# A change to a kernel

A Trainium2 kernel in Tile for eight cores. Each change is traced through the code before it is run; then its result is given, and at the end why.

## The inputs

From the reference program:

~~~python
D_MODEL = 1024
BATCH = 1
SEQ = 512
DEPTH = 1
HEAD_DIM = 64
N_FOX_HEADS = 8
N_DIL_HEADS = 8
FOX_WIDTH = N_FOX_HEADS * HEAD_DIM
DIL_WIDTH = N_DIL_HEADS * HEAD_DIM
MIX_WIDTH = FOX_WIDTH + DIL_WIDTH
IN_WIDTH = 3 * FOX_WIDTH + N_FOX_HEADS + 3 * DIL_WIDTH
DILATION_PATTERNS = ((128, 1), (512, 4), (2048, 16))
Q_BLOCK = 128
RMS_EPS = 1e-6
NEG_INF = -1e30
PEER_HEADS = 8
PEER_NKEYS = 128
PEER_EXPERTS = PEER_NKEYS * PEER_NKEYS
PEER_TOPK = 16
PEER_QDIM = 256
PEER_HALF = PEER_QDIM // 2
PEER_CHUNK = 128
kernel_name = "hybrid_fox_dilated_peer_block"
_drawn_inputs = setup_float32
def setup_float32(seed: int = 0) -> dict:
    key = jax.random.key(0)
    ks = jax.random.split(key, 14)
    f32 = jnp.float32
    sd = D_MODEL ** -0.5
    x = jax.random.normal(ks[0], (BATCH, SEQ, D_MODEL), f32)
    norm1_g = 1.0 + 0.05 * jax.random.normal(ks[1], (DEPTH, D_MODEL), f32)
    w_in = jnp.concatenate([
        sd * jax.random.normal(ks[2], (DEPTH, D_MODEL, 3 * FOX_WIDTH), f32),
        0.1 * sd * jax.random.normal(ks[3], (DEPTH, D_MODEL, N_FOX_HEADS), f32),
        sd * jax.random.normal(ks[4], (DEPTH, D_MODEL, 3 * DIL_WIDTH), f32),
    ], axis=-1)
    b_forget = 3.0 + 0.1 * jax.random.normal(ks[5], (DEPTH, N_FOX_HEADS), f32)
    w_out = MIX_WIDTH ** -0.5 * jax.random.normal(ks[6], (DEPTH, MIX_WIDTH, D_MODEL), f32)
    norm2_g = 1.0 + 0.05 * jax.random.normal(ks[7], (DEPTH, D_MODEL), f32)
    peer_wq = sd * jax.random.normal(ks[8], (DEPTH, D_MODEL, PEER_HEADS * PEER_QDIM), f32)
    peer_subkeys = PEER_HALF ** -0.5 * jax.random.normal(ks[9], (DEPTH, PEER_HEADS, 2, PEER_NKEYS, PEER_HALF), f32)
    peer_u = sd * jax.random.normal(ks[10], (DEPTH, PEER_EXPERTS, D_MODEL), f32)
    peer_v = (PEER_HEADS ** -0.5) * jax.random.normal(ks[11], (DEPTH, PEER_EXPERTS, D_MODEL), f32)
    normf_g = 1.0 + 0.05 * jax.random.normal(ks[12], (D_MODEL,), f32)
    return {"x": x, "norm1_g": norm1_g, "w_in": w_in, "b_forget": b_forget, "w_out": w_out,
            "norm2_g": norm2_g, "peer_wq": peer_wq, "peer_subkeys": peer_subkeys,
            "peer_u": peer_u, "peer_v": peer_v, "normf_g": normf_g}
def setup_float32(seed=0):
    import zlib
    import numpy as np
    out = dict(_drawn_inputs(seed))
    spreads = {}
    factors = {'b_forget': 23.76}
    for name, (base, spread) in spreads.items():
        noise = np.random.default_rng([zlib.crc32(name.encode()), seed]).standard_normal(out[name].shape)
        drawn = base * np.exp(spread * noise) if base else spread * noise
        out[name] = __import__('jax').numpy.asarray(drawn.astype(out[name].dtype))
    for name, factor in factors.items():
        out[name] = (out[name] * factor).astype(out[name].dtype)
    return out
def setup_inputs():
    return {k: jnp.asarray(v).astype(jnp.bfloat16) for k, v in setup_float32(0).items()}
~~~

## The kernel

This version passes the check below. Parts that the changes do not touch are left out, as marked.

~~~python
import contextlib
import numpy as np
import ml_dtypes
from concourse import bass, mybir
F32 = mybir.dt.float32
BF = mybir.dt.bfloat16
U32 = mybir.dt.uint32
ALU = mybir.AluOpType
ACTF = mybir.ActivationFunctionType
AX = mybir.AxisListType
GROUPS = [list(range(8))]
ALL = ("core_a", "core_b", "hbm")
EPS = 1e-6
BIG = 1e30
def input_shard_spec():
    return {
        "b_forget": (None, ALL),
        "peer_wq": (None, None, ALL),
        "peer_subkeys": (None, ALL, None, None, None),
        "peer_u": (None, ALL, None),
        "peer_v": (None, ALL, None),
    }
def _dil_tables():
    dist = 384 + np.arange(128)[:, None] - np.arange(512)[None, :]
    mult = ((dist <= 128).astype(np.int32) + (dist % 4 == 0) + (dist % 16 == 0)) * (dist >= 0)
    out = np.empty((8, 128, 512), np.float32)
    for h in range(8):
        bias = np.log(np.maximum(mult, 1)) - 2.0 ** (-(h + 1)) * dist
        out[h] = -np.where(mult > 0, bias, -BIG)
    return out.reshape(8 * 128, 512)
def kernel(tc, ins, outs):
# ... lines 32 to 36 left out
    iot8 = np.tile(np.repeat(np.arange(128), 8), (128, 1))
    sel32 = (np.arange(128)[:, None] % 32 == np.arange(128)[None, :] % 32)
# ... lines 39 to 41 left out
    cf = np.tile(np.arange(128), (128, 2)).astype(np.uint32).view(np.float32)
# ... lines 43 to 52 left out
    with tc.sbuf_pool(name="const", bufs=1) as cp, tc.sbuf_pool(name="big", bufs=1) as bp, \
# ... lines 54 to 57 left out
        xs = [ov.tile([128, 2, 1024], BF, name=f"x_sb{h}", offset=32768 + 4096 * h) for h in range(2)]
        cbf_sb = cp.tile([128, 512], BF, name="cbf_sb")
        def load_x(t):
            nc.sync.dma_start(out=xs[t // 2][:, t % 2, :], in_=x[128 * t:128 * (t + 1), :])
# ... lines 62 to 66 left out
        grows = cp.tile([8, 128], BF, name="grows")
        nc.gpsimd.dma_start(out=grows[0:8, :], in_=ins["norm1_g"][0].rearrange("(o p) -> o p", p=128))
        g2row = cp.tile([1, 1024], BF, name="g2row")
        nc.gpsimd.dma_start(out=g2row[:], in_=ins["norm2_g"][0:1, :])
        g2p = cp.tile([1, 1024], BF, name="g2p")
# ... lines 72 to 74 left out
        bfor_b = cp.tile([128, 1], BF, name="bfor_b")
        nc.gpsimd.dma_start(out=bfor_b[:], in_=ins["b_forget"][0:1, :].broadcast_to([128, 1]))
        bfor = cp.tile([128, 1], F32, name="bfor")
        nc.gpsimd.tensor_copy(bfor[:], bfor_b[:])
        sel32 = cp.tile([128, 128], F32, name="sel32")
        nc.gpsimd.tensor_copy(sel32[:], cbf_sb[:, 384:512])
        w_sb = ov.tile([128, 8, 385], BF, name="w_sb", offset=57344)
        def load_w(i, c0, n):
            nc.sync.dma_start(out=w_sb[:, :, i:i + n],
                              in_=w_in[:, bass.ds(sp * n + c0, n)].rearrange("(o p) c -> p o c", p=128))
# ... lines 85 to 91 left out
        dil_sb = cp.tile([128, 512], F32, name="dil_sb")
        nc.sync.dma_start(out=dil_sb[:], in_=c_dil[bass.ds(sp * 128, 128), :])
        wo_sb = ov.tile([128, 8, 1024], BF, name="wo_sb", offset=98304)
        nc.sync.dma_start(out=wo_sb[0:64], in_=w_out[0:512, :].rearrange("(r p) d -> p r d", p=64))
        nc.sync.dma_start(out=wo_sb[64:128], in_=w_out[512:1024, :].rearrange("(r p) d -> p r d", p=64))
        xos = [bp.tile([32, 1024], BF, name=f"xo_sb{h}") for h in range(2)]
# ... lines 98 to 100 left out
        u_sb = [ov.tile([128, 16, 256], BF, name=f"u_sb{b}", offset=8192 * b) for b in range(4)]
        wq_sb = bp.tile([128, 8, 256], BF, name="wq_sb")
        sk_sb = bp.tile([128, 2, 128], BF, name="sk_sb")
        cf_sb = cp.tile([128, 256], F32, name="cf_sb")
        iotau_sb = cf_sb[:].bitcast(U32).rearrange("p (a b) -> p a b", a=2)
        gfb = cp.tile([16, 1024], BF, name="gfb")
        iota_sb = cp.tile([128, 128, 8], BF, name="iota_sb")
        def load_u(lo, hi, hold=None):
            for b in range(lo, hi):
                if hold is not None:
                    nc.gpsimd.tensor_copy(u_sb[b // 2][0:1, 8 * (b % 2), 0:1], hold)
                for g in range(4):
                    nc.sync.dma_start(out=u_sb[b // 2][32 * g:32 * g + 32, 8 * (b % 2):8 * (b % 2) + 8, :],
                                      in_=u_loc[256 * b:256 * (b + 1), 256 * g:256 * g + 256].rearrange(
                                          "(e j) w -> j e w", j=32))
        epsc = cp.tile([128, 1], F32, name="epsc")
        nc.vector.memset(epsc[:], EPS)
        warm = cp.tile([128, 512], BF, name="warm")
        nc.vector.memset(warm[:], 0.0)
        def warm_up(n, after=None):
            wps = psa.tile([128, 512], F32, name="wps", tag="psa")
            for _ in range(n):
                with (tc.issue_after(after.ins) if after is not None else contextlib.nullcontext()):
                    last = nc.tensor.matmul(wps[:], lhsT=warm[:, 0:128], rhs=warm[:], start=True, stop=True)
            return last
        warm_up(9)
        def pin(after):
            return tc.issue_after(after.ins) if after is not None else contextlib.nullcontext()
        def rms_rstd(dst, ssq, n):
            nc.scalar.activation(dst, ssq, ACTF.Ln, bias=epsc[0:n, :], scale=1.0 / 1024)
            nc.scalar.activation(dst, dst, ACTF.Exp, scale=-0.5)
        def norm1(h):
            xn = ov.tile([128, 2, 1024], BF, name=f"xn{h}", offset=40960 + 4096 * h)
            tps = [(psb if h and d else psa).tile([128, 4, 2, 128], BF, name="tp", tag="psb" if h and d else "psa")
                   for d in range(2)]
            for tl in range(2):
                xt = xs[h][:, tl, :]
                junk = ov.tile([128, 1024], BF, name="junk", offset=65536 + 2048 * (2 * h + tl))
                ss = cp.tile([128, 2], F32, name=f"ss{h}{tl}")
                rstd = cp.tile([128, 1], F32, name=f"rstd{h}{tl}")
# ... lines 141 to 150 left out
        def evac_g(dst, ps, d, act):
            if act:
                return nc.scalar.activation(dst, ps, ACTF.Copy, scale=gT[:, d:d + 1])
            else:
                return nc.vector.tensor_scalar(out=dst, in0=ps, scalar1=gT[:, d:d + 1], scalar2=None, op0=ALU.mult)
        xnTs = [ov.tile([128, 8, 256], BF, name=f"xnT{h}", offset=49152 + 4096 * h) for h in range(2)]
        def evac1(h, tps):
            for d in range(8):
                evac_g(xnTs[h][:, d, :], tps[d // 4][:, d % 4].rearrange("p t c -> p (t c)"), d, d // 4)
        qTs = [bp.tile([128, 256], BF, name=f"qT{h}") for h in range(2)]
        kTs = [bp.tile([128, 256], BF, name=f"kT{h}") for h in range(2)]
        def proj_qk(h, i, dst, after=None):
            ps = psb.tile([128, 256], F32, name="ps_qk", tag="psb")
            with pin(after):
                for d in range(8):
                    nc.tensor.matmul(ps[:], lhsT=w_sb[:, d, 128 * i:128 * i + 128], rhs=xnTs[h][:, d, :],
                                     start=(d == 0), stop=(d == 7))
            if h == 1:
                nc.scalar.activation(dst[:], ps[:], ACTF.Copy, scale=-0.125 if i == 0 else 1.0)
            elif i == 0:
                nc.vector.tensor_scalar(out=dst[:], in0=ps[:], scalar1=-0.125, scalar2=None, op0=ALU.mult)
            else:
                nc.vector.tensor_copy(dst[:], ps[:])
        cb = cp.tile([128, 512], F32, name="cb")
        def forget(h, after=None):
            z_ps = (psa if h else psu).tile([128, 256], F32, name="z_ps", tag="psa" if h else "psu")
# ... lines 177 to 179 left out
            az = wp.tile([128, 256], F32, name="az", bufs=1)
            zm = wp.tile([128, 256], F32, name="zm", bufs=1)
# ... lines 182 to 190 left out
        vaug = bp.tile([128, 4, 2, 65], BF, name="vaug")
        nc.gpsimd.memset(vaug[:, :, :, 64:65], 1.0)
        def proj_v(ts, pool, tag, copy, after=None):
            n = len(ts)
            v_ps = pool.tile([128, n, 128], F32, name="v_ps", tag=tag)
            with pin(after):
                for k, t in enumerate(ts):
                    for d in range(8):
                        last = nc.tensor.matmul(v_ps[:, k, :], lhsT=xnTs[t // 2][:, d, 128 * (t % 2):128 * (t % 2) + 128],
                                                rhs=w_sb[:, d, 256:384], start=(d == 0), stop=(d == 7))
            copy(vaug[:, ts[0]:ts[0] + n, :, 0:64], v_ps[:].rearrange("p t (a b) -> p t a b", a=2))
            return last
        def scores(qb, hd, after=None):
            W = 128 * (qb + 1)
            pr = slice(64 * hd, 64 * hd + 64)
            s_ps = psa.tile([128, 512], F32, name="s_ps", tag="psa")
# ... lines 207 to 216 left out
        os_ = [bp.tile([128, 2, 128], BF, name=f"o_sb{h}") for h in range(2)]
        lastexp = [None]
        lastred = [None]
        def att_p(qb, hd, s_ps, after=None, afterv=None):
            W = 128 * (qb + 1)
            s_sb = wp.tile([128, 512], F32, name="s_sb", bufs=3)
            nm = wp.tile([128, 1], F32, name="nm", bufs=4)
            bias = cb[:, 0:W] if hd == 0 else dil_sb[:, 512 - W:512]
            with pin(afterv):
                lastred[0] = nc.vector.tensor_tensor_reduce(out=s_sb[:, 0:W], in0=s_ps[:, 0:W], in1=bias, scale=1.0, scalar=3e38,
                                               op0=ALU.add, op1=ALU.min, accum_out=nm[:])
            p_sb = wp.tile([128, 512], BF, name="p_sb", bufs=4)
            with pin(after):
                lastexp[0] = nc.scalar.activation(p_sb[:, 0:W], s_sb[:, 0:W], ACTF.Exp, bias=nm[:], scale=-1.0)
            return p_sb
        def att_t(qb, p_sb, after=None, afterc=None):
            W = 128 * (qb + 1)
            pt_ps = pst.tile([128, 512], BF, name="pt_ps", tag="pst")
            with pin(after):
                for kb in range(qb + 1):
                    last = nc.tensor.transpose(pt_ps[:, 128 * kb:128 * kb + 128], p_sb[:, 128 * kb:128 * kb + 128],
                                               ident)
            pT = wp.tile([128, 512], BF, name="pT", bufs=3)
            with pin(afterc):
                nc.vector.tensor_copy(pT[:, 0:W], pt_ps[:, 0:W])
            return pT, last
        def att_o(qb, hd, pT, o_ps, after=None):
            with pin(after):
                for kb in range(qb + 1):
                    last = nc.tensor.matmul(o_ps[:, qb % 2, hd, :], lhsT=pT[:, 128 * kb:128 * kb + 128],
                                            rhs=vaug[:, kb, hd, :], start=(kb == 0), stop=(kb == qb))
            return last
        def att_z(h, o_ps, after=None):
            rz = wp.tile([128, 2, 2, 1], F32, name="rz", bufs=2)
            with pin(after):
                nc.vector.reciprocal(rz[:], o_ps[:, :, :, 64:65])
            return nc.vector.tensor_tensor(out=os_[h][:].rearrange("p t (a b) -> p t a b", a=2), in0=o_ps[:, :, :, 0:64],
                                    in1=rz[:].broadcast_to([128, 2, 2, 64]), op=ALU.mult)
        mxs = [ov.tile([16, 8, 2, 128], BF, name=f"mx{h}", offset=40960 + 4096 * h) for h in range(2)]
        xgs = [ov.tile([128, 2, 1024], BF, name=f"xg{h}", offset=49152 + 4096 * h) for h in range(2)]
        hs = [bp.tile([128, 256], F32, name=f"h_sb{h}") for h in range(2)]
        xn2s = [bp.tile([32, 1024], BF, name=f"xn2{h}") for h in range(2)]
        def e1(h):
            mx = mxs[h]
            with tc.collective(replica_groups=GROUPS, shared_outs=[mx[:]], sems=1, stream=f"e1{h}") as cc:
                inc = cc.remote_dma_broadcast_einops(mx[:], os_[h][:], remote_sem=cc.sems[0],
                                                     rearrange="R (S p) t h -> S p R t h")
                cc.wait_inc(cc.sems[0], inc, acquire=[mx[:]])
        lastmt = [None]
        def mix_t(h, after=None):
            mt_ps = pst.tile([128, 8, 2, 16], BF, name="mt_ps", tag="pst")
            with pin(after):
                for r in range(8):
                    for t in range(2):
                        last = nc.tensor.transpose(mt_ps[:, r, t, :], mxs[h][:, r, t, :], ident[0:16, 0:16])
            mT = bp.tile([128, 8, 32], BF, name=f"mT{h}")
            lastmt[0] = (nc.scalar.copy if h else nc.vector.tensor_copy)(mT[:], mt_ps[:].rearrange("p r t q -> p r (t q)"))
            return mT, last
        def out_proj(h, mT, after=None):
            hp = [psb.tile([128, 256], F32, name="h_ps", tag="psb") for n in range(2)]
            with pin(after):
                for c in range(4):
                    nc.tensor.matmul(hp[c // 2][32 * c:32 * c + 32, :], lhsT=ident[0:32, 0:32],
                                     rhs=xos[h][:, 256 * c:256 * c + 256], start=True, stop=False)
                for r in range(8):
                    for c in range(4):
                        lastp = nc.tensor.matmul(hp[c // 2][32 * c:32 * c + 32, :], lhsT=mT[:, r, :],
                                                 rhs=wo_sb[:, r, 256 * c:256 * c + 256], start=False, stop=(r == 7))
            return hp, lastp
        def norm2(h, hp, lastp, later=None, afterv=None):
            junk2 = wp.tile([128, 256], BF, name="junk2", bufs=1)
            sq = cp.tile([128, 1], F32, name=f"sq{h}")
# ... lines 289 to 291 left out
            sq_ps = pst.tile([128, 1], F32, name="sq_ps", tag="pst")
            if later:
                lastp = later(lastp)
            with tc.issue_after(lastp.ins):
                lastp = nc.tensor.matmul(sq_ps[:], lhsT=sel32[:], rhs=sq[:], start=True, stop=True)
            rstd2 = cp.tile([128, 1], F32, name=f"rstd2{h}")
            rms_rstd(rstd2[:], sq_ps[:], 128)
            for c in range(4):
# ... lines 300 to 302 left out
                if c > 1:
                    aft1 = nc.scalar.activation(dst, src, ACTF.Copy, scale=rstd2[pr, :])
                else:
                    with pin(afterv):
                        aft0 = nc.vector.tensor_scalar(out=dst, in0=src, scalar1=rstd2[pr, :],
                                                       scalar2=None, op0=ALU.mult)
            return lastp, aft0, aft1
        lasth = [None]
        def keep_h(h, hp, aft):
            with tc.issue_after(aft.ins):
                nc.scalar.copy(hs[h][0:64, :], hp[0][0:64, :])
                lasth[0] = nc.scalar.copy(hs[h][64:128, :], hp[1][64:128, :])
        def e2(h):
            xg = xgs[h]
            with tc.collective(replica_groups=GROUPS, shared_outs=[xg[:]], sems=1, stream=f"e2{h}") as cc:
                inc = cc.remote_dma_broadcast_einops(xg[:], xn2s[h][:], remote_sem=cc.sems[0],
                                                     repeat="R (t p) d -> S (R p) t d", sizes={"t": 2})
                cc.wait_inc(cc.sems[0], inc, acquire=[xg[:]])
        xTs = [bp.tile([128, 8, 256], BF, name=f"xT{h}") for h in range(2)]
        lastev = [None, None]
        def tok_t(h, after=None):
            with pin(after):
                for dd in range(4):
                    pool, tag = (psb, "psb") if (dd > 1) != (h == 1) else (psa, "psa")
                    tp = pool.tile([128, 2, 2, 128], BF, name="tp", tag=tag)
                    for e in range(2):
                        d = 2 * dd + e
                        for t in range(2):
                            last = nc.tensor.transpose(tp[:, e, t, :], xgs[h][:, t, 128 * d:128 * d + 128], ident)
                    for e in range(2):
                        d = 2 * dd + e
                        lastev[dd % 2] = evac_g(xTs[h][:, d, :], tp[:, e].rearrange("p t c -> p (t c)"), d + 8, dd % 2)
            return last
        uT = ov.tile([128, 16, 4, 128, 2], BF, name="uT", offset=65536)
        def u_block(i, after=None):
            with pin(after):
                src = u_sb[i // 4][:, 4 * (i % 4):4 * (i % 4) + 4, :].rearrange("p e w -> p (e w)").bitcast(U32)
                dst = uT[:, i].rearrange("p c e b -> p (c e b)").bitcast(U32)
                last = nc.vector.transpose(out=dst.rearrange("p (c e k) -> p e c k", c=4, e=4),
                                    in_=src.rearrange("p (e c k) -> p e c k", e=4, c=4))
            return last
        tps = norm1(0)
        tps1 = norm1(1)
        gps = pst.tile([128, 8], BF, name="gps", tag="pst")
        nc.tensor.transpose(gps[:], grows[:], ident[0:8, 0:8])
        gT = cp.tile([128, 16], F32, name="gT")
        nc.vector.tensor_copy(gT[:, 0:8], gps[:])
# ... lines 350 to 355 left out
        forget(0)
        proj_v([0, 1], psb, "psb", nc.vector.tensor_copy)
        o_a = psu.tile([128, 2, 2, 65], F32, name="o_ps", tag="psu")
        for hd in (1, 0):
            pt_ps = pst.tile([128, 3, 128], BF, name="pt_ps", tag="pst")
            pT = wp.tile([128, 512], BF, name="pT", bufs=3)
            for k in range(2):
                s_ps = sa[k] if hd else scores(1 - k, 0)[0]
                p_sb = att_p(1 - k, hd, s_ps)
                for kb in range(2 - k):
                    lastpt = nc.tensor.transpose(pt_ps[:, 2 * k + kb, :], p_sb[:, 128 * kb:128 * kb + 128], ident)
            nc.vector.tensor_copy(pT[:, 0:384], pt_ps[:].rearrange("p a b -> p (a b)"))
            att_o(1, hd, pT[:, 0:256], o_a)
# ... lines 369 to 372 left out
        sA, last = scores(3, 1)
        sB, last = scores(2, 1, last)
# ... lines 375 to 377 left out
        for g in range(4):
            nc.sync.dma_start(out=wq_sb[32 * g:32 * g + 32].rearrange("j (c b) k -> j c (b k)", b=2),
                              in_=wq_loc[256 * g:256 * g + 256, :].rearrange("(c j b) k -> j c (b k)", c=4, b=2))
        load_u(1, 2, os_[0][0:1, 0, 0:1])
        o_b = psu.tile([128, 2, 2, 65], F32, name="o_ps", tag="psu")
        mT, last = mix_t(0, last)
        pA = att_p(3, 1, sA, None, lastmt[0])
        pB = att_p(2, 1, sB)
        last = proj_v([2], psa, "psa", nc.scalar.copy, last)
        hp, last = out_proj(0, mT, last)
        last = proj_v([3], psa, "psa", nc.scalar.copy, last)
        sC, last = scores(3, 0, last)
        ha = norm2(0, hp, last)
        gps2 = pst.tile([128, 8], F32, name="gps2", tag="pst")
        last = ha[0]
        for d in range(8):
            with pin(last):
                last = nc.tensor.matmul(gps2[:, d:d + 1], lhsT=g2p[:, 128 * d:128 * d + 128], rhs=ident[0:1, 0:1],
                                        start=True, stop=True)
        nc.scalar.copy(gT[:, 8:16], gps2[:])
        sD, last = scores(2, 0, last)
        pC = att_p(3, 0, sC, ha[2])
        pD = att_p(2, 0, sD)
        keep_h(0, hp, lastexp[0])
        tA, last = att_t(3, pA, last)
        tB, last = att_t(2, pB, last)
        last = warm_up(2, last)
        tC, last = att_t(3, pC, last)
        last = att_o(3, 1, tA, o_b, last)
        last = att_o(2, 1, tB, o_b, last)
        tD, last = att_t(2, pD, last)
        last = att_o(3, 0, tC, o_b, last)
        last = lasta = att_o(2, 0, tD, o_b, last)
        e2(0)
        nc.gpsimd.tensor_copy(sk_sb[0:1, 0, 0:1], xn2s[0][0:1, 1023:1024])
        nc.sync.dma_start(out=sk_sb[:], in_=sk_loc.rearrange("h k d -> k h d"))
        nc.gpsimd.tensor_copy(cf_sb[0:1, 0:1], xn2s[0][0:1, 1023:1024])
        nc.sync.dma_start(out=cf_sb[:], in_=c_f[:, :])
        load_u(2, 3, xn2s[0][0:1, 1023:1024])
        v_sb = [ov.tile([128, 4, 1024], BF, name=f"v_sb{b}", offset=8192 * b) for b in range(4)]
        def load_v(b):
            nc.gpsimd.tensor_copy(v_sb[b][0:1, 0, 0:1], xTs[1][0:1, 0, 0:1] if b < 2 else rts[1][0:1, 1, 47:48])
            nc.sync.dma_start(out=v_sb[b][:], in_=v_loc[512 * b:512 * (b + 1), :].rearrange("(i p) d -> p i d", p=128))
        rects = [(0, 1, 16), (1, 1, 8), (2, 2, 5), (4, 4, 3), (8, 8, 1)]
        NC_ = sum(n * b for _, n, b in rects)
        rrs = []
        rts = []
        def route_q(half, q2, p, after=None, ds=range(8), ps=None):
            pool, tag = (pst, "pst") if p else (psu, "psu") if half else (psa, "psa")
            if ps is None:
                ps = pool.tile([128, 256], F32, name="ps_q2", tag=tag)
            with pin(after):
                for d in ds:
                    last = nc.tensor.matmul(ps[:], lhsT=wq_sb[:, d, 128 * p:128 * p + 128], rhs=xTs[half][:, d, :],
                                            start=(d == 0), stop=(d == 7))
            if 7 not in ds:
                return last, ps
            nc.scalar.copy(q2[:, p, :], ps[:])
            return last
        def route_s(half, q2, after):
            s_ps = pst.tile([128, 2, 2, 128], F32, name="sc_ps", tag="pst")
            with pin(after):
                for t in range(2):
                    for p in range(2):
                        last = nc.tensor.matmul(s_ps[:, t, p, :], lhsT=q2[:, p, 128 * t:128 * t + 128],
                                                rhs=skT[:, p, :], start=True, stop=True)
            return s_ps, last
        def route(half, s_ps, after=None, aftere=None, afterx=None, fill=None):
            vals = bp.tile([128, 2, 2, 16], F32, name="vals", bufs=2)
            for t in range(2):
                pk = wp.tile([128, 2, 128], F32, name="pk")
# ... lines 449 to 452 left out
                for p in range(2):
                    with pin(afterx if t and p else None):
                        nc.vector.max(out=vals[:, t, p, 0:8], in_=pk[:, p, :])
                    pk2 = wp.tile([128, 128], F32, name="pk2")
# ... lines 457 to 459 left out
            idx = bp.tile([128, 2, 2, 16], U32, name="idx", bufs=2)
# ... lines 461 to 469 left out
            dv = bp.tile([128, 2, 2, 16], F32, name="dv", bufs=2)
            nc.vector.tensor_tensor(out=dv[:], in0=vals[:], in1=vals[:, :, :, 0:1].broadcast_to([128, 2, 2, 16]),
                                    op=ALU.subtract)
            nc.vector.tensor_scalar(out=dv[:, :, 0, :], in0=dv[:, :, 0, :], scalar1=-0.015625, scalar2=None,
                                    op0=ALU.add)
            cd = bp.tile([128, 2, NC_], F32, name="cd", bufs=2)
            ci = bp.tile([128, 2, NC_], U32, name="ci", bufs=2)
            o = 0
            for a0, n, b in rects:
                src_a = dv[:, :, 0, a0:a0 + n].unsqueeze(3).broadcast_to([128, 2, n, b])
                src_b = dv[:, :, 1, 0:b].unsqueeze(2).broadcast_to([128, 2, n, b])
                ia = idx[:, :, 0, a0:a0 + n].unsqueeze(3).broadcast_to([128, 2, n, b])
                ib = idx[:, :, 1, 0:b].unsqueeze(2).broadcast_to([128, 2, n, b])
                dsti = slice(o, o + n * b)
                nc.vector.tensor_tensor(out=cd[:, :, dsti].rearrange("p t (a b) -> p t a b", a=n), in0=src_a,
# ... lines 485 to 490 left out
            top = bp.tile([128, 2, 16], F32, name="top", bufs=2)
# ... lines 492 to 494 left out
            for t in range(2):
                with pin(after):
                    nc.vector.max(out=top[:, t, 0:8], in_=cd[:, t, :])
                cd2 = wp.tile([128, NC_], F32, name="cd2")
# ... lines 499 to 501 left out
            ge = bp.tile([128, 2, 16], F32, name="ge", bufs=2)
            gz = bp.tile([128, 2], F32, name="gz", bufs=2)
            with pin(aftere):
                lastg = nc.scalar.activation(ge[:], top[:], ACTF.Exp)
            ids = bp.tile([128, 2, 2, 16], U32, name="ids", bufs=2)
            nc.vector.tensor_scalar(out=ids[:, 0], in0=top[:].bitcast(U32), scalar1=7, scalar2=127,
# ... lines 508 to 510 left out
            rt = bp.tile([128, 2, 48], BF, name="rt", bufs=2)
            nc.vector.tensor_copy(rt[:, :, 0:32].rearrange("p t (j k) -> p j t k", j=2), ids[:])
            rts.append(rt)
            if half == 0:
                route_z(0, ge, gz, rt)
            else:
                later.append(lambda: route_z(1, ge, gz, rt))
            return lastg, lastt
        later = []
        def route_z(half, ge, gz, rt):
            nc.vector.tensor_reduce(out=gz[:], in_=ge[:], axis=AX.X, op=ALU.add)
            nc.vector.reciprocal(gz[:], gz[:])
            nc.vector.tensor_tensor(out=rt[:, :, 32:48], in0=ge[:], in1=gz[:].unsqueeze(2).broadcast_to([128, 2, 16]),
                                    op=ALU.mult)
            rr = bp.tile([16, 8, 2, 48], BF, name="rr", bufs=2)
            with tc.collective(replica_groups=GROUPS, shared_outs=[rr[:]], sems=1, stream=f"e3{half}") as cc:
                inc = cc.remote_dma_broadcast_einops(rr[:], rt[:], remote_sem=cc.sems[0],
                                                     rearrange="R (S q) t f -> S q R t f")
                cc.wait_inc(cc.sems[0], inc, acquire=[rr[:]])
            rrs.append(rr)
        aTs = [ov.tile([128, 16, 256], BF, name=f"aT{h}", offset=32768 + 8192 * h) for h in range(2)]
        def hid_mm(h, i, after=None):
            pool, tag = (psb, "psb") if (h, i) == (0, 6) else (psa, "psa")
            ps = pool.tile([128, 2, 256], F32, name="hid_ps", tag=tag)
            with pin(after):
                for e in range(2):
                    for d in range(8):
                        last = nc.tensor.matmul(ps[:, e, :], lhsT=uT[:, i + e, d // 2, :, d % 2], rhs=xTs[h][:, d, :],
                                                start=(d == 0), stop=(d == 7))
            return ps, last
        def hid_g(h, i, ps, after=None):
            with pin(after):
                return nc.scalar.activation(aTs[h][:, i:i + 2, :], ps[:], ACTF.Gelu)
        def hid(h, i, after=None, afterg=None):
            ps, last = hid_mm(h, i, after)
            return last, hid_g(h, i, ps, afterg)
        grs = []
        ros = []
        def gates_ro(half, after):
            rr = rrs[half]
            ro_ps = pst.tile([128, 3, 2, 16], BF, name="ro_ps", tag="pst")
            rc = bp.tile([16, 2, 3, 8, 16], BF, name="rc", bufs=2)
            with pin(after):
                for t in range(2):
                    nc.gpsimd.tensor_copy(rc[:, t].rearrange("q j r k -> q r j k"),
                                          rr[:, :, t, :].rearrange("q r (j k) -> q r j k", j=3))
                    for j in range(3):
                        last = nc.tensor.transpose(ro_ps[:, j, t, :], rc[:, t, j].rearrange("q r k -> q (r k)"),
                                                   ident[0:16, 0:16])
            ro = bp.tile([128, 3, 32], BF, name="ro", bufs=2)
            nc.scalar.copy(ro[:], ro_ps[:].rearrange("p j t q -> p j (t q)"))
            ros.append(ro)
            return last
        def gates(half, after=None, mid=None):
            ro = ros[half]
            lastv = []
            gT_sb = ov.tile([128, 8, 16, 32], BF, name="gT_sb", offset=49152 + 8192 * half)
            for q in range(4):
                oh = wp.tile([128, 2, 128, 8], BF, name="oh", bufs=3)
                def bc(j):
                    return ro[:, j, 8 * q:8 * q + 8].unsqueeze(1).broadcast_to([128, 128, 8])
                with pin(after):
                    nc.vector.tensor_tensor(out=oh[:, 0], in0=iota_sb[:], in1=bc(0), op=ALU.is_equal)
                    nc.vector.tensor_tensor(out=oh[:, 1], in0=iota_sb[:], in1=bc(1), op=ALU.is_equal)
                lastv.append(nc.vector.tensor_tensor(out=oh[:, 1], in0=oh[:, 1], in1=bc(2), op=ALU.mult))
                if mid and q == 1:
                    mid()
                for g in range(2):
                    g_ps = psb.tile([128, 4, 128], F32, name="g_ps", tag="psb")
                    for tt in range(4):
                        t = 4 * g + tt
                        nc.tensor.matmul(g_ps[:, tt, :], lhsT=oh[:, 1, :, t], rhs=oh[:, 0, :, t],
                                         start=True, stop=True)
                    t0 = 8 * q + 4 * g
                    nc.any.tensor_copy(gT_sb[:, :, :, t0:t0 + 4].rearrange("p s i t -> p t (s i)"), g_ps[:])
            gr = ov.tile([128, 8, 16, 32], BF, name="gr", offset=98304 + 8192 * half)
            with tc.collective(replica_groups=GROUPS, shared_outs=[gr[:]], sems=1, stream=f"e4{half}") as cc:
                inc = cc.remote_dma_broadcast_einops(gr[:], gT_sb[:], remote_sem=cc.sems[0],
                                                     rearrange="R p S i t -> S p R i t")
                cc.wait_inc(cc.sems[0], inc, acquire=[gr[:]])
            grs.append(gr)
            return lastv
        zb = att_z(1, o_b)
        e1(1)
        load_u(3, 6, os_[1][0:1, 0, 0:1])
        last = tok_t(0, lasta)
        ul = lastev[0]
        for i in range(2):
            ul = u_block(i, ul)
        skT = bp.tile([128, 2, 128], BF, name="skT")
        skp = pst.tile([128, 2, 128], BF, name="skp", tag="pst")
        for p in range(2):
            with pin(last):
                last = nc.tensor.transpose(skp[:, p, :], sk_sb[:, p, :], ident)
        with pin(ul):
            ul = nc.vector.tensor_copy(skT[:], skp[:])
        for i in range(2, 6):
            ul = u_block(i, ul)
        q2a = bp.tile([128, 2, 256], BF, name="q2", bufs=2)
        last = route_q(0, q2a, 0, last)
        mT, last = mix_t(1, last)
        last, q2p = route_q(0, q2a, 1, last, range(4))
        hp, last = out_proj(1, mT, last)
        h0 = []
        def fill0(after):
            after = route_q(0, q2a, 1, after, range(4, 8), q2p)
            return after
        hb = norm2(1, hp, last, fill0, ul)
        keep_h(1, hp, hb[2])
        e2(1)
        nc.gpsimd.tensor_copy(iota_sb[0:1, 0, 0:1], xn2s[1][0:1, 1023:1024])
        nc.sync.dma_start(out=iota_sb[:], in_=c_iota[:, :].rearrange("p (c t) -> p c t", t=8))
        nc.sync.dma_start(out=gfb[:], in_=ins["normf_g"][:].unsqueeze(0).broadcast_to([16, 1024]))
        load_u(6, 8, xn2s[1][0:1, 1023:1024])
        sc, last = route_s(0, q2a, hb[0])
        h0, last = hid_mm(0, 0, last)
        h1, last = hid_mm(0, 2, last)
        last = tok_t(1, last)
        gl = hid_g(0, 0, h0, lasth[0])
        gl = hid_g(0, 2, h1, gl)
        q2b = bp.tile([128, 2, 256], BF, name="q2", bufs=2)
        last = route_q(1, q2b, 0, last)
        last = route_q(1, q2b, 1, last)
        last, gl = hid(0, 4, last, gl)
        gea, rtt = route(0, sc, ul, gl, lastev[0], (6, 8))
        sc, last = route_s(1, q2b, last)
        ul = rtt
        for i in range(10, 16):
            ul = u_block(i, ul)
        for k in range(3, 8):
            last, gl = hid(0, 2 * k, last, gea)
            if k == 7:
                last = gates_ro(0, last)
        last, gl = hid(1, 0, last, gl)
        gea, rtt = route(1, sc, ul, gl)
        gates(0, rtt, later[0])
        for b in range(4):
            load_v(b)
        for k in range(1, 8):
            h, lastg = hid(1, 2 * k, last, gea)
            last = h
            if k == 3:
                last = gates_ro(1, h)
                lastv = gates(1)
        h16 = ov.tile([16, 4, 1024], F32, name="h16", offset=49152)
        for t in range(4):
            for c in range(4):
                p0 = 32 * c + 16 * (t % 2)
                nc.sync.dma_start(out=h16[:, t, 256 * c:256 * c + 256], in_=hs[t // 2][p0:p0 + 16, :])
        for half in range(2):
            with pin(lastv[1 + 2 * half]):
                for i in range(16):
                    a = aTs[half][:, i, :].rearrange("p (t s q) -> p t s q", t=2, s=8)
                    nc.vector.tensor_tensor(out=a, in0=a,
                                            in1=grs[half][:, :, i, :].rearrange("p s (t q) -> p t s q", t=2),
                                            op=ALU.mult)
        with tc.issue_after(lastg.ins):
            nc.scalar.preload_act_table_set("natural_log_exp_and_others")
        cuts = [[0, 512, 1024]] * 3 + [[0, 512, 896, 1024]]
        pes = [ov.tile([128, 1024], BF, name=f"pe_sb{t}", offset=65536 + 8192 * t) for t in range(4)]
        rss = [ov.tile([128, 1024], BF, name=f"rs{t}", offset=67584 + 8192 * t) for t in range(4)]
        hfs = [ov.tile([16, 1024], F32, name=f"hf{t}", offset=98304 + 8192 * (t % 2)) for t in range(4)]
        hgs = [ov.tile([16, 1024], F32, name=f"hg{t}", offset=102400 + 8192 * (t % 2)) for t in range(4)]
        ssfs = [cp.tile([16, 3], F32, name=f"ssf{t}") for t in range(4)]
        def expert_out(t, n, after=None):
            cs = slice(cuts[t][n], cuts[t][n + 1])
            w = cs.stop - cs.start
            ps = psa.tile([128, 512], F32, name="pe_ps", tag="psa")
            with pin(after):
                for i in range(16):
                    last = nc.tensor.matmul(ps[:, 0:w], lhsT=aTs[t // 2][:, i, 128 * (t % 2):128 * (t % 2) + 128],
                                            rhs=v_sb[i // 4][:, i % 4, cs], start=(i == 0), stop=(i == 15))
            nc.scalar.copy(pes[t][:, cs], ps[:, 0:w])
            with tc.collective(replica_groups=GROUPS, shared_outs=[rss[t][:, cs]], sems=1, stream=f"e5{t}{n}") as cc:
                inc = cc.remote_dma_broadcast_einops(rss[t][:, cs], pes[t][:, cs], remote_sem=cc.sems[0],
                                                     rearrange="R (S p) d -> S (R p) d")
                cc.wait_inc(cc.sems[0], inc, acquire=[rss[t][:, cs]])
            return last
        def residual(t, n, after):
            cs = slice(cuts[t][n], cuts[t][n + 1])
            w = cs.stop - cs.start
            pool, tag = (pst, "pst") if n == 1 else (psu, "psu")
            rd = pool.tile([128, 512], F32, name="rd_ps", tag=tag)
            with pin(after):
                last = nc.tensor.matmul(rd[0:16, 0:w], lhsT=sel32[0:16, 0:16], rhs=h16[:, t, cs], start=True, stop=False)
            return rd, last
        bsums = [cp.tile([16, 1], F32, name=f"bsum{t}") for t in range(4)]
        def mean_in(t):
            if len(cuts[t]) == 4:
                nc.vector.tensor_tensor(out=ssfs[t][:, 0:1], in0=ssfs[t][:, 0:1], in1=ssfs[t][:, 1:2], op=ALU.add)
            return nc.vector.tensor_scalar(out=bsums[t][:], in0=ssfs[t][:, 0:1], scalar1=1.0 / 1024, scalar2=EPS,
                                           op0=ALU.mult, op1=ALU.add)
        def reduce_in(t, n, after, rd=None):
            cs = slice(cuts[t][n], cuts[t][n + 1])
            w = cs.stop - cs.start
            jf = wp.tile([16, 512], BF, name="jf")
            if rd is not None:
                with pin(after):
                    last = nc.tensor.matmul(rd[0:16, 0:w], lhsT=sel_sb[:, 0:16], rhs=rss[t][:, cs], start=False,
                                            stop=True)
                nc.scalar.activation(jf[:, 0:w], rd[0:16, 0:w], ACTF.Square, accum_out=ssfs[t][:, n:n + 1])
                if n == 1:
                    after = mean_in(t)
                with (pin(after) if n == 1 else contextlib.nullcontext()):
                    nc.vector.tensor_tensor(out=hgs[t][:, cs], in0=rd[0:16, 0:w], in1=gfb[:, cs], op=ALU.mult)
                return last
            rd = psb.tile([128, 512], F32, name="rd_ps", tag="psb")
            q = w // 4
            with pin(after):
                for c in range(4):
                    last = nc.tensor.matmul(rd[32 * c:32 * c + 32, 0:q], lhsT=sel_sb[:, 0:32],
                                            rhs=rss[t][:, cs.start + q * c:cs.start + q * c + q], start=True, stop=True)
            for c in range(4):
                cc_ = slice(cs.start + q * c, cs.start + q * c + q)
                nc.vector.tensor_tensor(out=hfs[t][:, cc_], in0=rd[32 * c:32 * c + 16, 0:q], in1=h16[:, t, cc_],
                                        op=ALU.add)
            nc.scalar.activation(jf[:, 0:w], hfs[t][:, cs], ACTF.Square, accum_out=ssfs[t][:, n:n + 1])
            nc.vector.tensor_tensor(out=hgs[t][:, cs], in0=hfs[t][:, cs], in1=gfb[:, cs], op=ALU.mult)
            return last
        def finish_tile(t):
            rf = wp.tile([16, 1], F32, name="rf")
            n = len(cuts[t]) - 2
            if n == 1:
                mean_in(t)
# ... lines 735 to 737 left out
            of = ov.tile([16, 1024], BF, name="of", offset=69632 + 8192 * t)
            nc.vector.tensor_scalar(out=of[:, 0:640], in0=hgs[t][:, 0:640], scalar1=rf[:], scalar2=None, op0=ALU.mult)
            nc.scalar.activation(of[:, 640:1024], hgs[t][:, 640:1024], ACTF.Copy, scale=rf[:])
            og = ov.tile([128, 1024], BF, name="og", offset=71680 + 8192 * t)
            with tc.collective(replica_groups=GROUPS, shared_outs=[og[:]], sems=1, stream=f"e6{t}") as cc:
                inc = cc.remote_dma_broadcast_einops(og[:], of[:], remote_sem=cc.sems[0],
                                                     repeat="R p d -> S (R p) d")
                cc.wait_inc(cc.sems[0], inc, acquire=[og[:]])
            nc.sync.dma_start(out=out[0, 128 * t:128 * t + 128, :], in_=og[:])
        for t in range(4):
            last = expert_out(t, 0)
            if t:
                last = reduce_in(t - 1, 0, last)
                last = reduce_in(t - 1, 1, last)
                finish_tile(t - 1)
            last = expert_out(t, 1)
        last = reduce_in(3, 0, last)
        last = expert_out(3, 2, last)
        rd2, last = residual(3, 2, last)
        rd1, last = residual(3, 1, last)
        last = reduce_in(3, 1, last, rd1)
# ... lines 759 to 761 left out
~~~

## The check

Each version is built for the chip and then run in the instruction-level simulator with its race detector on. The run must end, and the outputs must be finite and agree with the reference within bounds. A version can fail by a data race, a semaphore race, a deadlock, NaN or inf, wrong values, a read of memory that it has not written, or a refusal by the build. The simulator fills memory that was never written with NaN and refuses most reads of bytes that still belong to an earlier tile. Tile gives a tile its slot at its first write; tiles of one tag take their slots in the order in which the code first writes them, while other ready work may be reordered; a deadlock over slots is found when the kernel is built.

## Change 1, to the kernel above

~~~diff
--- before.py
+++ after.py
@@ -561,35 +561,45 @@
             nc.scalar.copy(ro[:], ro_ps[:].rearrange("p j t q -> p j (t q)"))
             ros.append(ro)
             return last
-        def gates(half, after=None, mid=None):
+        gTs = []
+        def gates_oh(half, q, after=None):
             ro = ros[half]
-            lastv = []
-            gT_sb = ov.tile([128, 8, 16, 32], BF, name="gT_sb", offset=49152 + 8192 * half)
-            for q in range(4):
-                oh = wp.tile([128, 2, 128, 8], BF, name="oh", bufs=3)
-                def bc(j):
-                    return ro[:, j, 8 * q:8 * q + 8].unsqueeze(1).broadcast_to([128, 128, 8])
+            oh = wp.tile([128, 2, 128, 8], BF, name="oh", bufs=3)
+            def bc(j):
+                return ro[:, j, 8 * q:8 * q + 8].unsqueeze(1).broadcast_to([128, 128, 8])
+            with pin(after):
+                nc.vector.tensor_tensor(out=oh[:, 0], in0=iota_sb[:], in1=bc(0), op=ALU.is_equal)
+                nc.vector.tensor_tensor(out=oh[:, 1], in0=iota_sb[:], in1=bc(1), op=ALU.is_equal)
+            return oh, nc.vector.tensor_tensor(out=oh[:, 1], in0=oh[:, 1], in1=bc(2), op=ALU.mult)
+        def gates_mm(half, q, oh, after=None):
+            if q == 0:
+                gTs.append(ov.tile([128, 8, 16, 32], BF, name=f"gT_sb{half}", offset=49152 + 8192 * half))
+            for g in range(2):
+                g_ps = psb.tile([128, 4, 128], F32, name="g_ps", tag="psb")
                 with pin(after):
-                    nc.vector.tensor_tensor(out=oh[:, 0], in0=iota_sb[:], in1=bc(0), op=ALU.is_equal)
-                    nc.vector.tensor_tensor(out=oh[:, 1], in0=iota_sb[:], in1=bc(1), op=ALU.is_equal)
-                lastv.append(nc.vector.tensor_tensor(out=oh[:, 1], in0=oh[:, 1], in1=bc(2), op=ALU.mult))
-                if mid and q == 1:
-                    mid()
-                for g in range(2):
-                    g_ps = psb.tile([128, 4, 128], F32, name="g_ps", tag="psb")
                     for tt in range(4):
                         t = 4 * g + tt
-                        nc.tensor.matmul(g_ps[:, tt, :], lhsT=oh[:, 1, :, t], rhs=oh[:, 0, :, t],
-                                         start=True, stop=True)
-                    t0 = 8 * q + 4 * g
-                    nc.any.tensor_copy(gT_sb[:, :, :, t0:t0 + 4].rearrange("p s i t -> p t (s i)"), g_ps[:])
-            gr = ov.tile([128, 8, 16, 32], BF, name="gr", offset=98304 + 8192 * half)
+                        after = nc.tensor.matmul(g_ps[:, tt, :], lhsT=oh[:, 1, :, t], rhs=oh[:, 0, :, t],
+                                                 start=True, stop=True)
+                t0 = 8 * q + 4 * g
+                nc.scalar.copy(gTs[half][:, :, :, t0:t0 + 4].rearrange("p s i t -> p t (s i)"), g_ps[:])
+            return after
+        def e4(half):
+            if half == 0:
+                grs.extend(ov.tile([128, 8, 16, 32], BF, name=f"gr{h}", offset=98304 + 8192 * h) for h in range(2))
+            gr = grs[half]
             with tc.collective(replica_groups=GROUPS, shared_outs=[gr[:]], sems=1, stream=f"e4{half}") as cc:
-                inc = cc.remote_dma_broadcast_einops(gr[:], gT_sb[:], remote_sem=cc.sems[0],
+                inc = cc.remote_dma_broadcast_einops(gr[:], gTs[half][:], remote_sem=cc.sems[0],
                                                      rearrange="R p S i t -> S p R i t")
                 cc.wait_inc(cc.sems[0], inc, acquire=[gr[:]])
-            grs.append(gr)
-            return lastv
+            return gr
+        def weigh(half, gr, after):
+            with pin(after):
+                for i in range(16):
+                    a = aTs[half][:, i, :].rearrange("p (t s q) -> p t s q", t=2, s=8)
+                    last = nc.vector.tensor_tensor(out=a, in0=a, in1=gr[:, :, i, :].rearrange("p s (t q) -> p t s q", t=2),
+                                                   op=ALU.mult)
+            return last
         zb = att_z(1, o_b)
         e1(1)
         load_u(3, 6, os_[1][0:1, 0, 0:1])
@@ -643,34 +653,45 @@
                 last = gates_ro(0, last)
         last, gl = hid(1, 0, last, gl)
         gea, rtt = route(1, sc, ul, gl)
-        gates(0, rtt, later[0])
+        oh0, vl = gates_oh(0, 0, rtt)
+        oh1, vl = gates_oh(0, 1, vl)
+        later[0]()
         for b in range(4):
             load_v(b)
-        for k in range(1, 8):
-            h, lastg = hid(1, 2 * k, last, gea)
-            last = h
-            if k == 3:
-                last = gates_ro(1, h)
-                lastv = gates(1)
-        h16 = ov.tile([16, 4, 1024], F32, name="h16", offset=49152)
-        for t in range(4):
-            for c in range(4):
-                p0 = 32 * c + 16 * (t % 2)
-                nc.sync.dma_start(out=h16[:, t, 256 * c:256 * c + 256], in_=hs[t // 2][p0:p0 + 16, :])
-        for half in range(2):
-            with pin(lastv[1 + 2 * half]):
-                for i in range(16):
-                    a = aTs[half][:, i, :].rearrange("p (t s q) -> p t s q", t=2, s=8)
-                    nc.vector.tensor_tensor(out=a, in0=a,
-                                            in1=grs[half][:, :, i, :].rearrange("p s (t q) -> p t s q", t=2),
-                                            op=ALU.mult)
+        last = hid(1, 2, last, gea)[0]
+        last = gates_mm(0, 0, oh0, last)
+        oh0, vl = gates_oh(0, 2, vl)
+        last = hid(1, 4, last, gea)[0]
+        last = gates_mm(0, 1, oh1, last)
+        oh1, vl = gates_oh(0, 3, vl)
+        last = hid(1, 6, last, gea)[0]
+        last = gates_mm(0, 2, oh0, last)
+        last = gates_ro(1, last)
+        oh0, vl = gates_oh(1, 0, vl)
+        last = hid(1, 8, last, gea)[0]
+        last = gates_mm(0, 3, oh1, last)
+        gr0 = e4(0)
+        oh1, vl = gates_oh(1, 1, vl)
+        last = hid(1, 10, last, gea)[0]
+        last = hid(1, 12, last, gea)[0]
+        last = gates_mm(1, 0, oh0, last)
+        last, lastg = hid(1, 14, last, gea)
+        last = gates_mm(1, 1, oh1, last)
+        vl = weigh(0, gr0, vl)
+        h16s = []
+        def load_h16(h):
+            h16s.append(ov.tile([16, 2, 1024], F32, name=f"h16{h}", offset=49152 + 8192 * h))
+            for t in range(2):
+                for c in range(4):
+                    p0 = 32 * c + 16 * t
+                    nc.sync.dma_start(out=h16s[h][:, t, 256 * c:256 * c + 256], in_=hs[h][p0:p0 + 16, :])
+        load_h16(0)
         with tc.issue_after(lastg.ins):
             nc.scalar.preload_act_table_set("natural_log_exp_and_others")
         cuts = [[0, 512, 1024]] * 3 + [[0, 512, 896, 1024]]
         pes = [ov.tile([128, 1024], BF, name=f"pe_sb{t}", offset=65536 + 8192 * t) for t in range(4)]
         rss = [ov.tile([128, 1024], BF, name=f"rs{t}", offset=67584 + 8192 * t) for t in range(4)]
-        hfs = [ov.tile([16, 1024], F32, name=f"hf{t}", offset=98304 + 8192 * (t % 2)) for t in range(4)]
-        hgs = [ov.tile([16, 1024], F32, name=f"hg{t}", offset=102400 + 8192 * (t % 2)) for t in range(4)]
+        hfs, hgs = [], []
         ssfs = [cp.tile([16, 3], F32, name=f"ssf{t}") for t in range(4)]
         def expert_out(t, n, after=None):
             cs = slice(cuts[t][n], cuts[t][n + 1])
@@ -692,7 +713,7 @@
             pool, tag = (pst, "pst") if n == 1 else (psu, "psu")
             rd = pool.tile([128, 512], F32, name="rd_ps", tag=tag)
             with pin(after):
-                last = nc.tensor.matmul(rd[0:16, 0:w], lhsT=sel32[0:16, 0:16], rhs=h16[:, t, cs], start=True, stop=False)
+                last = nc.tensor.matmul(rd[0:16, 0:w], lhsT=sel32[0:16, 0:16], rhs=h16s[t // 2][:, t % 2, cs], start=True, stop=False)
             return rd, last
         bsums = [cp.tile([16, 1], F32, name=f"bsum{t}") for t in range(4)]
         def mean_in(t):
@@ -722,7 +743,7 @@
                                             rhs=rss[t][:, cs.start + q * c:cs.start + q * c + q], start=True, stop=True)
             for c in range(4):
                 cc_ = slice(cs.start + q * c, cs.start + q * c + q)
-                nc.vector.tensor_tensor(out=hfs[t][:, cc_], in0=rd[32 * c:32 * c + 16, 0:q], in1=h16[:, t, cc_],
+                nc.vector.tensor_tensor(out=hfs[t][:, cc_], in0=rd[32 * c:32 * c + 16, 0:q], in1=h16s[t // 2][:, t % 2, cc_],
                                         op=ALU.add)
             nc.scalar.activation(jf[:, 0:w], hfs[t][:, cs], ACTF.Square, accum_out=ssfs[t][:, n:n + 1])
             nc.vector.tensor_tensor(out=hgs[t][:, cs], in0=hfs[t][:, cs], in1=gfb[:, cs], op=ALU.mult)
@@ -745,7 +766,19 @@
                 cc.wait_inc(cc.sems[0], inc, acquire=[og[:]])
             nc.sync.dma_start(out=out[0, 128 * t:128 * t + 128, :], in_=og[:])
         for t in range(4):
-            last = expert_out(t, 0)
+            last = expert_out(t, 0, last if t == 0 else None)
+            if t == 0:
+                oh0, vl = gates_oh(1, 2, vl)
+                oh1, vl = gates_oh(1, 3, vl)
+                last = gates_mm(1, 2, oh0, last)
+                last = gates_mm(1, 3, oh1, last)
+                weigh(1, e4(1), vl)
+                load_h16(1)
+                last = expert_out(t, 1, last)
+                for k in range(4):
+                    hfs.append(ov.tile([16, 1024], F32, name=f"hf{k}", offset=98304 + 8192 * (k % 2)))
+                    hgs.append(ov.tile([16, 1024], F32, name=f"hg{k}", offset=102400 + 8192 * (k % 2)))
+                continue
             if t:
                 last = reduce_in(t - 1, 0, last)
                 last = reduce_in(t - 1, 1, last)
~~~

### Trace

1. Hunks in order.
- Hunk 1 splits `gates` into `gates_oh` (tag `oh`, bufs=3), `gates_mm` (tag `psb`, lists `gTs`) and `e4` (`grs`, streams `e40`, `e41`), and adds `weigh` (`aTs` times `gr`). The PSUM evacuation changes from `nc.any.tensor_copy` to `nc.scalar.copy`.
- Hunk 2 interleaves these with `hid(1, 2..14)`, moves `gates_ro(1)` behind `gates_mm(0, 2)`, and splits `h16` into `h16s[0]` and `h16s[1]`. `hfs` and `hgs` become empty lists.
- Hunks 3 and 4 index `h16s[t // 2][:, t % 2, ...]` in `residual` and `reduce_in`.
- Hunk 5 makes trip t=0 of the last loop do the second part of half 1, `expert_out(0, 1)`, then fill `hfs`/`hgs` and `continue`.

2. Overlay bytes per partition. `gTs[h]` takes 8·16·32·2 = 8192 at 49152 + 8192h, so 49152–57344 and 57344–65536. `h16s[h]` takes 2·1024·4 = 8192 at the same two places. `grs[h]` takes 98304–106496 and 106496–114688. `hf0/hg0` fill 98304–106496 and `hf1/hg1` fill 106496–114688. `uT` is 65536–98304, and `aTs` is 32768–49152. Nothing reaches beyond the former regions, so space does not grow.

3. Does `h16s[0]` overwrite `gTs[0]` before it is sent? `gr0 = e4(0)` traces the read of `gTs[0][:]` ahead of `load_h16(0)`, so the load is a write after a traced read. `gTs[1]` lies in the other 8 KiB and is still being filled at that moment: q=0 and q=1 are written and q=2 and q=3 come later. The old single 16 KiB `h16` would have covered it; the split one does not. `h16s[1]` is created in `load_h16(1)`, after `weigh(1, e4(1), vl)`. Both loads follow their senders.

4. Does `gTs[0]` land on live `xgs` at 49152–57344? The readers are the transposes of `tok_t(0)` and `tok_t(1)`, both traced before `route(1, ...)`, while `gTs[0]` is made in `gates_mm(0, 0)`. `gTs[1]` at 57344 covers `w_sb` (8·385·2 = 6160 bytes), whose last printed reader is `proj_v([3], ...)`.

5. Are `grs` and `hfs` ordered? Both `gr` tiles are created in `e4(0)`, over `wo_sb`, last read by `out_proj(1, ...)`, well before. `gr1` is first written by `e41`. `hfs.append` stands after `weigh(1, ...)`, the last reader of `gr1`, and the first user is `reduce_in(0, 0, ...)` in trip t=1, so the lists hold four entries by then. `hf2` shares bytes with `hf0`, to be first written after tile 0's work; the relative creation order hf0, hf2 is as before.

6. The `oh` ring, three slots, by order of first write: (0,0) s0, (0,1) s1, (0,2) s2, (0,3) s0, (1,0) s1, (1,1) s2, (1,2) s0, (1,3) s1. Can a reuse wait on something behind it?
- (0,3) needs `gates_mm(0, 0)`, which sits on TensorE behind `hid(1, 2)` and needs oh (0,0).
- (1,0) needs `gates_mm(0, 1)` and `ros[1]`.
- (1,1) needs `gates_mm(0, 2)`.
- (1,2) needs `gates_mm(0, 3)`, and (1,3) needs `gates_mm(1, 0)`, which is chained before `hid(1, 14)`.

Each consumer is ahead of the point where its slot is wanted. Python names match too: `oh0` carries (0,0), (0,2), (1,0), (1,2) and `oh1` carries (0,1), (0,3), (1,1), (1,3), each consumed before rebinding.

7. Does `gates_ro(1, last)` close a cycle? It needs `rrs[1]`, appended by `later[0]()`, called right after oh (0,1). That `route_z` needs `ge` and `rt` of route 1 and a collective. TensorE at the transposes waits on that collective, and nothing in it needs a later matmul. `load_v` for b ≥ 2 reads `rts[1][0:1, 1, 47:48]`, written by the same `route_z`, still called first. No cycle through the exchange.

8. Does the VectorE chain with `weigh(0)` stall against TensorE? VectorE is pinned (1,1), then 16 multiplies needing `gr0`, then (1,2), (1,3), `weigh(1)`. `gr0` needs the eight ScalarE copies of `g_ps` from half 0, all from matmuls chained before `hid(1, 10)`. `gates_mm(1, 0)` and `(1, 1)` need oh that precede `weigh(0)`. `expert_out(0, 0, last)` reads `aTs[0]` and waits for `weigh(0)`; `gates_mm(1, 2)` follows it on TensorE and needs (1,2), which needs only `weigh(0)`. Forward everywhere. `expert_out(2, ...)` reads `aTs[1]`, weighed by code traced in trip 0.

9. PSUM. `g_ps` is 4·128·4 = 2048 bytes, one bank, four independent `start=True` matmuls in disjoint columns, none continuing an accumulation. The Trainium skill's PSUM page says a start flag clears written bits over the bank but leaves the data, so the earlier three results survive. The `psb` slots are freed by ScalarE copies that depend on these matmuls; the next `psb` users are the `rd_ps` tiles, later in code. ScalarE may read PSUM and write bf16 to SBUF, so the engine change is legal, including the strided output.

10. Is the set of gate columns complete? For each half q runs 0..3 and g 0..1, with `t0 = 8 * q + 4 * g` giving 0, 4, ..., 28, which fills all 32. First trip: q=0 creates the tile. Middle: half 1, q=2 writes 16 and 20. Last: q=3, g=1 writes 28–31, before `e4(1)`. No NaN bytes are sent.

11. `h16` indices. Old: `h16[:, t]` from `hs[t // 2][32c + 16(t % 2)...]`. New: h=1, t=1, c=3 gives p0 = 112, read as `h16s[1][:, 1]` for t=3. They match. `residual(3, ...)` runs after both loads and keeps float32 operands starting at partition 0.

12. Overlay of `uT` by `pes`/`rss`: `expert_out(0, 0)` is chained after `hid(1, 14)` and `gates_mm(1, 1)`, and its tiles overlap `uT` with traced reads only earlier. Remote writes to `rss` go through `tc.collective` with `shared_outs`; how its ready signal is placed is inside the builder, but the relation of `rss` to the last `hid` is unchanged. Collective order is the same program on every core: `e40`, `e500`, `e41`, `e501`. `e500` depends on `weigh(0)` only, so a core waiting there is not owed `e41`.

13. Activation tables: `preload_act_table_set` still follows `lastg`, bound by `hid(1, 14)`. After it ScalarE receives only copies, squares and the unseen lines of `finish_tile`. The added `g_ps` copies use Copy; the Trainium skill's ScalarE page says cheap functions such as copy appear in every set. `aTs[1]` is weighed after its Gelus by data.

14. Removed names `lastv` and `h16` have no printed reader left. Parts of `finish_tile` and the last lines are left out and are not guessed at.

15. Weighing: no fault was followed to a failure. The riskiest new access is `load_h16(0)` writing 49152–57344 while half 1's gates are still being built; it is closed by `offset=49152 + 8192 * h` together with `gr0 = e4(0)` standing before it. The `oh` ring with VectorE pinned through `weigh(0)` comes next, and its waits all point backward. The forecast is that the version passes, with the residual risk in slot scheduling and collective placement.

Verdict before the run: it passes the check (chance of passing: 86 in 100).

### Result

The version passed the check.

## Why change 1 passed

A near version read memory that it had not written, or went out of bounds:

~~~text
concourse.bass_interp.WorkerFailure: Worker process crashed during simulation: 1 (exit code 1), 2 (exit code 1), 3 (exit code 1), 4 (exit code 1), 5 (exit code 1), 6 (exit code 1), 7 (exit code 1), 8 (exit code 1)
Worker 1 raised RuntimeError: Attempt to read data for sbuf tensor rt_1199 (id: 158) accessed memory that's uninitialized
(The other workers' errors are in this exception's `raised`, and on stderr.)
~~~

From that version to this one:

~~~diff
--- before.py
+++ after.py
@@ -654,9 +654,9 @@
         last, gl = hid(1, 0, last, gl)
         gea, rtt = route(1, sc, ul, gl)
-        for b in range(4):
-            load_v(b)
         oh0, vl = gates_oh(0, 0, rtt)
         oh1, vl = gates_oh(0, 1, vl)
         later[0]()
+        for b in range(4):
+            load_v(b)
         last = hid(1, 2, last, gea)[0]
         last = gates_mm(0, 0, oh0, last)
~~~

The place that could most easily have broken is the moved producer of `rts[1]`'s last columns. `load_v(b)` for b = 2 and 3 issues `nc.gpsimd.tensor_copy(v_sb[b][0:1, 0, 0:1], rts[1][0:1, 1, 47:48])`. `route` appends `rt` to `rts` after writing only `rt[:, :, 0:32]`. Columns 32 to 47 are written by `route_z`, which for half 1 is deferred: `later.append(lambda: route_z(1, ge, gz, rt))`.

Before the change `gates(0, rtt, later[0])` ran that lambda at `q == 1`, and `load_v` came after. The change removes that call, so the order must be restored by hand. It is: `later[0]()` stands before `for b in range(4): load_v(b)`, so the copy of column 47 is traced after its write and waits for it.

The near version put the loop directly after `route(1, sc, ul, gl)`. The tile existed in the list, so Python raised nothing, but the copy was traced before any write of column 47 and had no producer to wait for. The message agrees: a read of "sbuf tensor rt_1199" that is "uninitialized". The message names neither instruction nor column, but the two versions differ only in where the `load_v` loop stands, and its only read of a tile `rt` is `rts[1][0:1, 1, 47:48]`. The rule, that a read waits only for writes traced before it, comes from the code and this message.

The trace in hindsight. The forecast was right, and step 7 decided it: `load_v` for b ≥ 2 reads column 47 and `later[0]()` is "still called first". Step 15 ranked `load_h16(0)` and the `oh` ring as riskiest instead.

Step 12 gives its four collectives in the right order, but they are only the middle of the list: the code also traces the deferred `e31` before `e40`, and `e510` and the remaining `e5` and `e6` streams afterwards. Two of the trace's "only" claims are too strong. In step 12 `e500` does not depend on `weigh(0)` only, since the matmuls of `expert_out(0, 0, last)` also read `v_sb` and are pinned behind `gates_mm(1, 1)`. In step 8 the one-hot (1,2) does not need only `weigh(0)`, since it also reads `ros[1]` and, by step 6, takes the slot that `gates_mm(0, 3)` frees. Step 12's "a core waiting there" is also wrong: `cc.wait_inc` by default executes nothing and holds no engine, and this core's later accesses to `rss[0][:, cs]` wait for the count. All of these needs stand earlier in the code, so the forecast is not affected. Step 9's "one bank" recounts correctly: 4·128·4 = 2048.

The run settles the doubts of step 15 about slot scheduling and collective placement for this build and simulator; the chip is not run. Steps 12 and 14 leave builder behaviour and unseen lines open.

To carry over. When a callback that finishes a tile is moved or replaced by an explicit call, find every reader of the columns it writes, including one-element copies that only hold back a load, and check that the call still precedes them in the code.
